# A change to a kernel

A Trainium2 kernel in raw Bass. Each change is traced through the code before it is run; then its result is given, and at the end why.

## The inputs

From the reference program:

~~~python
D_MODEL = 1024
BATCH = 1
SEQ = 512
DEPTH = 2
CHUNK = 64
Q_BLOCK = 128
DSA_Q_BLOCK = 64
ROPE_THETA = 10000.0
HEAD_DIM = 64
LN_EPS = 1e-5
DIFF_HEADS = 4
DIFF_V_DIM = 2 * HEAD_DIM
DSA_HEADS = 8
IDX_HEADS = 4
DSA_TOPK_MAX = 256
IDX_W_SCALE = (IDX_HEADS * HEAD_DIM) ** -0.5
FOX_HEADS = 8
N_BRANCH = 3
BRANCH_WIDTH = 512
N_EXPERTS = 32
N_GROUPS = 4
EXPERTS_PER_GROUP = N_EXPERTS // N_GROUPS
TOP_K = 2
D_EXPERT = 512
MOE_BLOCK = 128
DEEPNORM_ALPHA = (2 * DEPTH) ** 0.25
DEEPNORM_BETA = (8 * DEPTH) ** -0.25
DIFF_QK_WIDTH = DIFF_HEADS * 2 * HEAD_DIM
DIFF_V_WIDTH = DIFF_HEADS * DIFF_V_DIM
DSA_WIDTH = DSA_HEADS * HEAD_DIM
IDX_Q_WIDTH = IDX_HEADS * HEAD_DIM
FOX_WIDTH = FOX_HEADS * HEAD_DIM
IN_SPLITS = (DIFF_QK_WIDTH, DIFF_QK_WIDTH, DIFF_V_WIDTH,
             DSA_WIDTH, DSA_WIDTH, DSA_WIDTH,
             IDX_Q_WIDTH, HEAD_DIM, IDX_HEADS,
             FOX_WIDTH, FOX_WIDTH, FOX_WIDTH, FOX_HEADS,
             N_BRANCH * D_MODEL)
def setup_inputs(seed: int = 0) -> dict:
    key = jax.random.key(seed)
    ks = jax.random.split(key, 20)
    def nrm(k, shape, scale):
        return jax.random.normal(k, shape, jnp.float32) * scale
    x = nrm(ks[0], (BATCH, SEQ, D_MODEL), 1.0)
    offset = jax.random.randint(ks[1], (BATCH, 1), 0, SEQ, dtype=jnp.int32)
    positions = offset + jnp.arange(SEQ, dtype=jnp.int32)[None, :]
    return {
        'x': x,
        'positions': positions,
        'ln_in_g': 1.0 + nrm(ks[2], (D_MODEL,), 0.02),
        'ln_in_b': nrm(ks[3], (D_MODEL,), 0.02),
        'w_in': nrm(ks[4], (DEPTH, D_MODEL, IN_WIDTH), D_MODEL ** -0.5),
        'b_forget': 3.0 + nrm(ks[5], (DEPTH, FOX_HEADS), 0.5),
        'diff_lam': nrm(ks[6], (DEPTH, 4, HEAD_DIM), 0.1),
        'diff_norm_g': 1.0 + nrm(ks[7], (DEPTH, DIFF_V_DIM), 0.02),
        'w_br': nrm(ks[8], (DEPTH, N_BRANCH, BRANCH_WIDTH, D_MODEL),
                    BRANCH_WIDTH ** -0.5 * DEEPNORM_BETA),
        'w_o': nrm(ks[9], (DEPTH, D_MODEL, D_MODEL), D_MODEL ** -0.5 * DEEPNORM_BETA),
        'ln1_g': 1.0 + nrm(ks[10], (DEPTH, D_MODEL), 0.02),
        'ln1_b': nrm(ks[11], (DEPTH, D_MODEL), 0.02),
        'w_router': nrm(ks[12], (D_MODEL, N_EXPERTS), D_MODEL ** -0.5),
        'b_router': nrm(ks[13], (N_EXPERTS,), 0.01),
        'w_gate': nrm(ks[14], (DEPTH, N_EXPERTS, D_MODEL, D_EXPERT), D_MODEL ** -0.5),
        'w_up': nrm(ks[15], (DEPTH, N_EXPERTS, D_MODEL, D_EXPERT), D_MODEL ** -0.5),
        'w_down': nrm(ks[16], (DEPTH, N_EXPERTS, D_EXPERT, D_MODEL),
                      D_EXPERT ** -0.5 * DEEPNORM_BETA),
        'ln2_g': 1.0 + nrm(ks[17], (DEPTH, D_MODEL), 0.02),
        'ln2_b': nrm(ks[18], (DEPTH, D_MODEL), 0.02),
    }
def setup_inputs(seed=0):
    import zlib
    import numpy as np
    out = dict(_drawn_inputs(seed))
    spreads = {}
    factors = {'diff_norm_g': 3.552}
    for name, (base, spread) in spreads.items():
        noise = np.random.default_rng([zlib.crc32(name.encode()), seed]).standard_normal(out[name].shape)
        drawn = base * np.exp(spread * noise) if base else spread * noise
        out[name] = __import__('jax').numpy.asarray(drawn.astype(out[name].dtype))
    for name, factor in factors.items():
        out[name] = (out[name] * factor).astype(out[name].dtype)
    return out
~~~

## The kernel

This version passes the check below. Parts that the changes do not touch are left out, as marked.

~~~python
import math
from contextlib import ExitStack
import numpy as np
import concourse.bass as bass
from concourse import mybir
ALU = mybir.AluOpType
ACT = mybir.ActivationFunctionType
AX = mybir.AxisListType
F32 = mybir.dt.float32
BF16 = mybir.dt.bfloat16
I32 = mybir.dt.int32
F32R = mybir.dt.float32r
U32 = mybir.dt.uint32
P = 128
T = 512
NT = T // P
D = 1024
KD = D // P
DEPTH = 2
assert DEPTH == 2
HD = 64
# ... lines 22 to 35 left out
IDX_H = 4
W_IN = 8012
COL = dict(dq=0, dk=512, dv=1024, sq=1536, sk=2048, sv=2560, iq=3072, ik=3328, iw=3392,
           fq=3396, fk=3908, fv=4420, ff=4932, g=4940)
BRANCHES = ("f", "d", "s")
# ... lines 41 to 50 left out
NTURN = NEXP // EPT
# ... lines 52 to 70 left out
    def __init__(self, book, name, sem, turns=NTURN):
        self.book, self.sem, self.turns = book, sem, turns
# ... lines 73 to 75 left out
        book.live[name] = self.n
    def tick(self, key=None, by=1):
        s = self.book.scope
        self.n[s] += by
        if key is not None:
            self.marks[key] = (s, self.n[s])
        return by
# ... lines 83 to 96 left out
    def at(self, key, l=0, i=NTURN - 1):
        s, n = self.marks.get(key, ("pre", 0))
        return self.value(s, n, l, i)
# ... lines 100 to 105 left out
        self.totals, self.marks, self.live, self.where, self.scope = {}, {}, {}, {}, "pre"
# ... lines 107 to 114 left out
        self.read = read
def trunk(nc, book, ins, out):
# ... lines 117 to 122 left out
    with ExitStack() as ctx:
        def sb(name, shape, dt=F32):
            return ctx.enter_context(nc.sbuf_tensor(name, shape, dt))
        def signal(name, turns=NTURN):
            return Signal(book, name, ctx.enter_context(nc.semaphore(name)), turns)
        ps = ctx.enter_context(nc.psum_tensor("ps", [P, 8, 512], F32))
        bank = [Bank(book, b, ps[:, b, :], ctx.enter_context(nc.semaphore(f"bank{b}_full")),
                     ctx.enter_context(nc.semaphore(f"bank{b}_read"))) for b in range(8)]
# ... lines 131 to 139 left out
        ring = sb("ring", [P, RING, PIECE])
# ... lines 141 to 159 left out
        br = sb("br", [P, NEXP])
        b_f = sb("b_f", [P, 1])
# ... lines 162 to 164 left out
        iw = sb("iw", [P, NT, IDX_H])
# ... lines 166 to 176 left out
        iqT = scr[:, 6144:7168].rearrange("p (b t) -> p b t", t=T)
        ikT = scr[:, 7168:7680]
# ... lines 179 to 184 left out
        z_turned = [scr[:, 14336:14848], scr[:, 14848:15360]]
# ... lines 186 to 193 left out
        ffx, ffe = scr[0:8, 15360:15872], scr[0:8, 15872:16384]
# ... lines 195 to 213 left out
        iwT = scr[0:IDX_H, 5120:5632]
# ... lines 215 to 264 left out
        small_land = signal("small_land")
# ... lines 266 to 269 left out
        hi_ready = signal("hi_ready")
        lo_ready = signal("lo_ready")
# ... lines 272 to 276 left out
        moments_ready = signal("moments_ready")
        iwT_ready = signal("iwT_ready")
        rstd_ready = signal("rstd_ready")
        h_ready = signal("h_ready")
# ... lines 281 to 286 stand in the diff
        lam_exp = signal("lam_exp")
        cum_ready = signal("cum_ready")
        keep_ready = signal("keep_ready")
        max_ready = signal("max_ready")
# ... lines 291 to 331 left out
        pieces = ["idx"]
        for b in BRANCHES:
            pieces += [b + "q", b + "k", b + "v", b + "g0", b + "g1", b + "br"]
        pieces += ["wo0", "wo1"]
        in_slot = {name: n % MRING for n, name in enumerate(pieces)}
        slots = [ring[:, s, :] for s in range(RING)]
        slots += [xslot[:, 0, :], xslot[:, 1, :], scr[:, 0:PIECE], wslot[:, :], scr[:, PIECE:2 * PIECE],
# ... lines 339 to 352 stand in the diff
        def unit_part(part, name, q):
            k, c = raw_unit(name, q).shape[1:]
            return part[:, unit_no[name, q] % 2, 0:k * c].rearrange("p (k c) -> p k c", c=c)
        def wo_raw(half, k):
            return cols(in_slot[f"wo{half}"])[:, k, :]
        def wo_lo(half, k):
            return ring_r[:, in_slot[f"wo{half}"], k * 512:(k + 1) * 512]
# ... lines 360 to 365 left out
            return cols(in_slot[br + "br"], KB)[:, k, :]
        def wbr_hi(k):
            return spare_r[:, k * D:(k + 1) * D]
        def wbr_lo(br, k):
# ... lines 370 to 376 stand in the diff
                return ("g", name[0], 4 * int(name[2]) + q)
            return (name, q)
        def wait_unit_used(eng, name, q, l):
            key = unit_end(name, q)
            if key is None:
                eng.wait_ge(unit_used.sem, unit_used.at((name, q), l))
            else:
                b = book.where.get(key, 0)
                eng.wait_ge(bank[b].full.sem, bank[b].full.at(key, l))
        last_reader = {"wo0": ("m", NT - 1, 0), "wo1": ("m", NT - 1, 1)}
        for b in BRANCHES:
            last_reader[b + "br"] = ("br", b, KD - 1)
        PIECES = [(0, 0), (0, 1)] + [p_ for e in range(1, EPT - 1) for p_ in ((e, 0), (e, 1), (e - 1, 2))]
        PIECES += [(EPT - 2, 2)] + [(EPT - 1, m) for m in range(3)]
        piece_no = {p_: n for n, p_ in enumerate(PIECES)}
# ... lines 392 to 409 left out
        def half_rows(q):
            return slice(64 * q, 64 * q + 64)
        with nc.Block() as block:
            def over_load(sp, one, j, b):
# ... lines 414 to 416 left out
                for s, w in enumerate((w_gate, w_up, w_down)):
                    src = w[one, bass.ds(e, 1)].rearrange("o q p c -> p (o q c)")
                    sp.dma_start(ring[:, s, :], src).then_inc(over_w.sem, over_w.tick(by=16))
# ... lines 420 to 439 left out
                book.scope = "tail"
                eng.reg_add(blocks_before[eng.engine], blocks_before[eng.engine], n_over)
            @block.sync
            def _(sp):
# ... lines 444 to 452 stand in the diff
                    sp.dma_start(turns[half_rows(q), :].bitcast(I32), positions[0, two(q)].partition_broadcast(64)).then_inc(
                        pos_land.sem, pos_land.tick("all", 16))
                sp.dma_start(cf[:, :], c_f32).then_inc(cf_land.sem, cf_land.tick("all", 16))
                for t in range(NT):
                    sp.dma_start(h[:, t, :], x[0, tok(t), :]).then_inc(x_land[t].sem, x_land[t].tick("x", 16))
                for src, dst in ((ln_in_g, ln_params["ln0"][0]), (ln_in_b, ln_params["ln0"][1])):
                    sp.dma_start(dst, src.partition_broadcast(P)).then_inc(ln0_land.sem, ln0_land.tick("ln0", 16))
                index_weights(slice(0, 1), "idx pre")
                for src, dst in ((c_bf16, cb[:, :]),
                                 (w_router.rearrange("(k p) e -> p k e", p=P), wr[:, :].rearrange("p (k e) -> p k e", e=NEXP)),
                                 (b_router.partition_broadcast(P), br[:, :])):
                    sp.dma_start(dst, src).then_inc(const_land.sem, const_land.tick("all", 16))
                count_blocks(sp)
                with sp.Fori(0, DEPTH) as l:
                    book.scope = "layer"
                    one = bass.ds(l, 1)
                    def multiplied(key, i=NTURN - 1):
                        b = book.where.get(key, 0)
                        sp.wait_ge(bank[b].full.sem, bank[b].full.at(key, l, i))
                        alone(sp)
                    def released(name):
# ... lines 474 to 480 stand in the diff
                            continue
                        s = in_slot[name]
                        if n == MRING:
                            sp.wait_ge(h_ready.sem, h_ready.start(l))
                            alone(sp)
                            for src, dst in (
                                    (b_forget[one, :].rearrange("o c -> c o"), b_f[FFT:FFT + 8, :]),
                                    (diff_lam[one].rearrange("o a d -> (o a d)").partition_broadcast(P),
                                     lamv[:, :, :].rearrange("p a d -> p (a d)")),
                                    (c_lam[one, :].rearrange("o c -> (o c)").partition_broadcast(P), laminit[:, :]),
                                    (diff_norm_g[one, :].rearrange("o c -> (o c)").partition_broadcast(P), norm_g[:, :])):
                                sp.dma_start(dst, src).then_inc(small_land.sem, small_land.tick("all", 16))
                        if n >= MRING:
                            released(pieces[n - MRING])
                        if name[1:] == "br":
                            parts = [(w_br[one, WBR[name[0]]].rearrange("o (k p) c -> p (o k) c", p=P), cols(s, KB))]
                        elif name[:2] == "wo":
                            c = int(name[2]) * BW
                            parts = [(w_o[one, :, c:c + BW].rearrange("o (k p) c -> p (o k) c", p=P), cols(s))]
# ... lines 500 to 502 left out
                        for src, dst in parts:
                            sp.dma_start(dst, src).then_inc(land[s].sem, land[s].tick(name, 16))
                    def expert_piece(n, key, cuts=1):
                        e, m = PIECES[n]
                        s, e = expert_slot(e, m), slice(e, e + 1)
                        src = (w_gate, w_up, w_down)[m][one, e].rearrange("o q p c -> p (o q c)")
                        for q in range(cuts):
                            part = slice(q * PIECE // cuts, (q + 1) * PIECE // cuts)
                            sp.dma_start(slots[s][:, part], src[:, part]).then_inc(land[s].sem, land[s].tick(key, 16))
# ... lines 512 to 514 left out
                    for n in range(XRING):
# ... lines 516 to 522 left out
                        elif s == H_SLOT:
                            multiplied("router")
                            sp.wait_ge(rows_written.sem, rows_written.at("all", l))
# ... lines 526 to 539 left out
                    for q in range(4):
                        cut = slice(q * UNIT, (q + 1) * UNIT)
                        for w, s in ((w_gate, gate_s), (w_up, up_s)):
                            sp.dma_start(s[:, cut], w[one, last].rearrange("o q p c -> p (o q c)")[:, cut]).then_inc(
                                last_gu[q].sem, last_gu[q].tick("gu", 16))
                    used(piece_ahead(3 * EPT - 1))
                    for q in range(4):
                        cut = slice(q * UNIT, (q + 1) * UNIT)
                        sp.dma_start(down_s[:, cut], w_down[one, last].rearrange("o q p c -> p (o q c)")[:, cut]).then_inc(
                            last_down[q].sem, last_down[q].tick("down", 16))
                    used(LN_LAST)
                    for src, dst in zip((ln2_g, ln2_b), ln_params["ln2"]):
                        sp.dma_start(dst, src[one, :].rearrange("o c -> (o c)").partition_broadcast(P)).then_inc(
# ... lines 553 to 579 left out
            def _(pe):
                mm = nc.tensor.matmul
                turn = {"pj": 0}
                def free(b, l=0, i=0):
                    pe.wait_ge(bank[b].read, bank[b].full.now(l, i))
                def filled(ins, b, key):
                    book.where[key] = b
                    ins.then_inc(bank[b].full.sem, bank[b].full.tick(key))
                def in_sbuf(b, key, l=0, i=NTURN - 1):
                    pe.wait_ge(bank[b].read, bank[b].full.at(key, l, i))
# ... lines 590 to 607 left out
                def split_product(out, a, b, first, last):
                    mm(out, a[0], b[1], start=first, stop=False)
                    mm(out, a[1], b[0], start=False, stop=False)
                    return mm(out, a[0], b[0], start=False, stop=last)
                def unit(name, q, l):
                    pe.wait_ge(lo_ready.sem, lo_ready.start(l) if unit_no[name, q] < 2 else lo_ready.at((name, q), l))
                    parts = [unit_part(part, name, q) for part in (w_hi, w_lo)]
                    return lambda k, c=slice(None): [part[:, k, c] for part in parts]
                def hT(k, c=slice(None)):
                    return hT_hi[:, k, c], hT_lo[:, k, c]
                def project(key, l, name, q, b=None):
                    if b is None:
                        b = turn["pj"] % 4
                        turn["pj"] += 1
                    w = unit(name, q, l)
                    free(b, l)
                    for k in range(KD):
                        ins = split_product(bank[b].t, w(k), hT(k), k == 0, k == KD - 1)
                    filled(ins, b, key)
                def projected(keys, l, name, first=0):
                    for n, key in enumerate(keys):
# ... lines 629 to 644 stand in the diff
                            alone(pe)
                            free(6, l)
                            alone(pe)
                            for u in range(NT):
                                ins = nc.tensor.transpose(bank[6].t[:, u * IDX_H:(u + 1) * IDX_H], iwT[:, tok(u)],
                                                          ident[0:IDX_H, 0:IDX_H])
                            filled(ins, 6, "iw")
                        for hd in range(IDX_H):
                            free(hd, l)
                            rows = slice(HD * (hd % 2), HD * (hd % 2) + HD)
                            ins = mm(bank[hd].t[:, 0:width(t)], iqT[rows, hd // 2, tok(t)],
                                     ikT[rows, 0:width(t)], start=True, stop=True)
                            filled(ins, hd, ("logit", t, hd))
                    turn["pj"] = 0
                def queries_keys_values(br, l):
                    for what in "qk":
                        name = br + what
                        projected([(name, n) for n in range(KB)], l, name, int(name == "fq"))
# ... lines 663 to 677 left out
                def attention(br, l):
                    if br == "f":
                        pe.wait_ge(cum_ready.sem, cum_ready.at("cum", l))
                    else:
                        pe.wait_ge(roped.sem, roped.at((br + "k", KB - 1), l))
# ... lines 683 to 749 left out
                        filled(nc.tensor.transpose(bank[b].t[:, 0:P], onorm[n % 2], ident), b, ("on", n))
# ... lines 751 to 964 left out
                pe.wait_ge(cf_land.sem, cf_land.at("all"))
                transpose_h("ln0")
                pe.wait_ge(const_land.sem, const_land.at("all"))
                for b in range(4, 8):
                    pe.sem_inc(bank[b].full.sem, bank[b].full.tick())
                    pe.sem_inc(bank[b].read, 1)
                pe.sem_inc(over_y.sem, over_y.tick())
                count_blocks(pe)
                with pe.Fori(0, DEPTH) as l:
                    book.scope = "layer"
                    for b in range(4):
                        pe.wait_ge(bank[b].read, bank[b].full.now(l))
# ... lines 977 to 988 left out
                    for b in range(8):
                        pe.wait_ge(bank[b].read, bank[b].full.now(l))
# ... lines 991 to 998 left out
            def _(act):
                rope_n = [0]
                split = [0]
                def filled(b, key, l=0, i=NTURN - 1):
                    act.wait_ge(bank[b].full.sem, bank[b].full.at(key, l, i))
                def in_sbuf(b, key, l=0, i=NTURN - 1):
                    act.wait_ge(bank[b].read, bank[b].full.at(key, l, i))
                def copy(dst, b, src, scale=1.0):
                    nc.scalar.activation(dst, src, ACT.Copy, scale=scale).then_inc(bank[b].read, 1)
                def take_hT(key, l=0, tiles=range(NT)):
                    for t in tiles:
                        for half in range(2):
                            b = h_bank(key, t, half)
                            filled(b, (key, t, half), l)
                            nc.scalar.activation(hT_hi[:, 4 * half:4 * half + 4, tok(t)], bank[b].t.rearrange(
                                "p (k c) -> p k c", c=P), ACT.Copy).then_inc(hT_hi_ready.sem,
                                                                            hT_hi_ready.tick((key, t, half)))
                def split_to(last, l):
                    while split[0] <= unit_no[last]:
                        name, q = units[split[0]]
                        s = in_slot[name]
                        act.wait_ge(land[s].sem, land[s].start(l) if name == "idx" else land[s].at(name, l))
                        if split[0] >= 2:
                            wait_unit_used(act, *units[split[0] - 2], l)
                        nc.scalar.activation(unit_part(w_hi, name, q), raw_unit(name, q), ACT.Copy).then_inc(
                            hi_ready.sem, hi_ready.tick((name, q)))
                        split[0] += 1
                def split_first(when, l=0):
                    s = in_slot["idx"]
                    for q in range(2):
                        act.wait_ge(land[s].sem, land[s].at("idx " + when, l))
                        nc.scalar.activation(unit_part(w_hi, "idx", q), raw_unit("idx", q), ACT.Copy).then_inc(
                            hi_ready.sem, hi_ready.tick((when, q)))
                def take_z(key, l, scale=1.0, after=None):
                    r = rope_n[0]
                    rope_n[0] += 1
                    b = book.where.get(key, 0)
                    filled(b, key, l)
                    if r >= 2:
                        act.wait_ge(roped.sem, roped.at(("n", r - 2), l))
                    nc.scalar.activation(z[r % 2], bank[b].t, ACT.Copy, scale=scale).then_inc(
                        z_ready.sem, z_ready.tick(r))
                    for p0 in range(0, P, 32):
# ... lines 1042 to 1047 stand in the diff
                    copy(dst, b, bank[b].t, sc)
                def exponents(l):
                    act.wait_ge(lam_prod.sem, lam_prod.at("lam", l))
                    nc.scalar.activation(lamw[:, 4:6], lamw[:, 2:4], ACT.Exp).then_inc(lam_exp.sem, lam_exp.tick("lam"))
# ... lines 1052 to 1056 left out
                def take_projections(br, l):
                    if br != "f":
                        for c in (KD - 2, KD - 1):
                            before = BRANCHES[BRANCHES.index(br) - 1]
                            in_sbuf(c % 4, ("br", before, c), l)
                    for what in "qk":
                        for n in range(KB):
                            key = (br + what, n)
                            split_to(units[unit_no[key] + 2], l)
# ... lines 1066 to 1081 left out
                def round_branch_weight(br, k, l):
                    s = in_slot[br + "br"]
                    act.wait_ge(land[s].sem, land[s].at(br + "br", l))
                    nc.scalar.activation(wbr_hi(k), wbr_raw(br, k), ACT.Copy).then_inc(
                        wbr_rounded.sem, wbr_rounded.tick((br, k)))
                def round_heads(br, m, b):
                    nc.scalar.activation(oT_hi[:, m // NT, tok(tile_of(m))], bank[b].t[:, 0:P], ACT.Copy).then_inc(
                        o_rounded.sem, o_rounded.tick((br, m)))
                def attention(br, l):
                    first = unit_no[br + "g0", 0]
                    for n in range(NSTEP + 4):
                        if n < NSTEP:
# ... lines 1094 to 1098 left out
                            for j in range(2):
                                b = 2 * (n % 2) + j
                                nc.scalar.activation(pbuf[:, n % 2, j, 0:W], bank[b].t[:, 0:W], ACT.Exp,
                                                     bias=neg_max[n % 2][:, j:j + 1],
                                                     accum_out=psum_row[n % 2][:, j:j + 1]).then_inc(bank[b].read, 1)
# ... lines 1104 to 1140 left out
                def output_parts(l):
                    def round_weight(half, k):
                        name = f"wo{half}"
                        act.wait_ge(land[in_slot[name]].sem, land[in_slot[name]].at(name, l))
                        nc.scalar.activation(wo_hi(half, k), wo_raw(half, k), ACT.Copy).then_inc(
                            wo_rounded.sem, wo_rounded.tick((half, k)))
                    round_weight(0, 0)
                    for c in range(KD):
                        act.wait_ge(y_summed.sem, y_summed.at(c, l))
                        nc.scalar.activation(y_hi[:, c, :], y_sum, ACT.Copy).then_inc(
                            y_rounded.sem, y_rounded.tick(c))
                        if c + 1 < KD:
# ... lines 1153 to 1159 left out
                for table, angle in ((cos, angle_c), (sin, angle_s)):
                    for q in range(2):
                        for g in range(2):
                            ins = nc.scalar.activation(table[half_rows(g), two(q)], angle[half_rows(q), :], ACT.Sin)
                ins.then_inc(act_seq.sem, act_seq.tick("trig"))
                count_blocks(act)
                with act.Fori(0, DEPTH) as l:
                    book.scope = "layer"
# ... lines 1168 to 1177 stand in the diff
                        for hd in range(IDX_H):
                            filled(hd, ("logit", t, hd), l)
                            if m >= 2:
                                act.wait_ge(dve_seq.sem, dve_seq.at(("weighed", m - 2), l))
                            nc.scalar.activation(relu[m % 2][:, 0:width(t)], bank[hd].t[:, 0:width(t)],
                                                 ACT.Relu).then_inc(bank[hd].read, 1)
# ... lines 1184 to 1189 left out
                    for t in range(NT):
# ... lines 1191 to 1195 left out
                        if t == NT - 2:
# ... lines 1197 to 1200 left out
                            nc.scalar.activation(aff[:, 0:NT - 1, :], bank[6].t[:, 0:(NT - 1) * NEXP].rearrange(
                                "p (t e) -> p t e", e=NEXP), ACT.Sigmoid).then_inc(bank[6].read, 1)
# ... lines 1203 to 1240 left out
            def _(dve):
# ... lines 1242 to 1246 left out
                def filled(b, key, l=0, i=NTURN - 1):
                    dve.wait_ge(bank[b].full.sem, bank[b].full.at(key, l, i))
                def in_sbuf(b, key, l=0, i=NTURN - 1):
                    dve.wait_ge(bank[b].read, bank[b].full.at(key, l, i))
                def split_to(last, l):
                    while split[0] <= unit_no[last]:
                        name, q = units[split[0]]
                        dve.wait_ge(hi_ready.sem, hi_ready.at((name, q), l))
                        V.tensor_tensor(unit_part(w_lo, name, q), raw_unit(name, q),
                                        unit_part(w_hi, name, q).bitcast(F32), ALU.subtract).then_inc(
                            lo_ready.sem, lo_ready.tick((name, q)))
                        split[0] += 1
                def take_hT(key, t, l):
                    for half in range(2):
                        b = h_bank(key, t, half)
                        dst = slice(4 * half, 4 * half + 4), tok(t)
                        dve.wait_ge(hT_hi_ready.sem, hT_hi_ready.at((key, t, half), l))
                        V.tensor_tensor(hT_lo[:, dst[0], dst[1]], bank[b].t.rearrange("p (k c) -> p k c", c=P),
                                        hT_hi[:, dst[0], dst[1]].bitcast(F32), ALU.subtract).then_inc(bank[b].read, 1)
                def split_first(when, l=0):
                    for q in range(2):
                        dve.wait_ge(hi_ready.sem, hi_ready.at((when, q), l))
                        V.tensor_tensor(unit_part(w_lo, "idx", q), raw_unit("idx", q),
                                        unit_part(w_hi, "idx", q).bitcast(F32), ALU.subtract).then_inc(
                            lo_ready.sem, lo_ready.tick((when, q)))
# ... lines 1272 to 1274 left out
                def moments_done(key, t, l):
# ... lines 1276 to 1280 left out
                    V.tensor_scalar(lameps[:, t:t + 1], moments[:, t, 1:2], EPS, None, ALU.add).then_inc(
                        moments_ready.sem, moments_ready.tick((key, t)))
                def normalise(key, t, l):
# ... lines 1284 to 1286 left out
                    if key == "ln2":
                        for half in range(2):
                            b, cut = c_bank(t, half), slice(half * 512, (half + 1) * 512)
                            V.scalar_tensor_tensor(h[:, t, cut], bank[b].t, moments[:, t, 0:1], ln_params[key][0][:, cut],
                                                   ALU.subtract, ALU.mult).then_inc(bank[b].read, 1)
# ... lines 1292 to 1297 left out
                    V.scalar_tensor_tensor(h[:, t, :], h[:, t, :], rstd[:, t:t + 1], ln_params[key][1],
                                           ALU.mult, ALU.add).then_inc(h_ready.sem, h_ready.tick((key, t)))
# ... lines 1300 to 1333 left out
                                if t == NT + 2:
                                    split_first("next", l)
                                take_hT("ln2", t - 3, l)
                def rope(r, key, src_key, dst, l):
# ... lines 1338 to 1344 stand in the diff
                    dve.wait_ge(roped.sem, roped.now(l))
                def index_scores(l):
                    m = 0
                    for t in range(1, NT):
                        W = width(t)
                        for hd in range(IDX_H):
                            in_sbuf(hd, ("logit", t, hd), l)
                            w1 = iw[:, t, hd:hd + 1]
                            if hd == 0:
                                ins = V.tensor_scalar(score[t], relu[m % 2][:, 0:W], w1, None, ALU.mult)
                            else:
                                ins = V.scalar_tensor_tensor(score[t], relu[m % 2][:, 0:W], w1, score[t], ALU.mult,
                                                             ALU.add)
                            link(ins, l, key=("weighed", m))
# ... lines 1359 to 1365 stand in the diff
                    dve.wait_ge(ffl_ready.sem, ffl_ready.at("ffl", l))
                    link(V.scalar_tensor_tensor(ffx, ffx, 0.0, ffe, ALU.min, ALU.subtract), l)
                    link(V.memset(c_parts, 0.0), l)
                    link(V.tensor_tensor_scan(cT, zeros[0:8, 0:1].to_broadcast([8, T]), ffx, 0.0, ALU.add, ALU.add), l)
# ... lines 1370 to 1394 left out
                def attention(br, l):
# ... lines 1396 to 1403 left out
                    def normalise(n):
# ... lines 1405 to 1411 left out
                        if br == "d":
                            link(V.tensor_tensor(rcl[n % 2], r[:, 1:2], neg_lam, ALU.mult), l)
                            link(V.tensor_scalar(pb[1], pb[1], rcl[n % 2], None, ALU.mult), l)
                            V.scalar_tensor_tensor(pb[0], pb[0], r[:, 0:1], pb[1], ALU.mult, ALU.add).then_inc(
# ... lines 1416 to 1420 left out
                    def take_probs(n):
# ... lines 1422 to 1425 left out
                        V.tensor_copy(ptb[:, n % 2, 512:512 + W], bank[5].t[:, 0:W]).then_inc(bank[5].read, 1)
                    def head_norm(n):
# ... lines 1428 to 1430 left out
                        V.scalar_tensor_tensor(onorm[n % 2], bank[b].t[:, 0:P], rms[n % 2], norm_g[:, :], ALU.mult,
                                               ALU.mult).then_inc(bank[b].read, 1)
                    def low_heads(m):
# ... lines 1434 to 1436 left out
                        V.tensor_tensor(oT_lo[:, at[0], at[1]], bank[b].t[:, 0:P], oT_hi[:, at[0], at[1]].bitcast(F32),
                                        ALU.subtract).then_inc(bank[b].read, 1)
# ... lines 1439 to 1458 left out
                def last_sum(br, l):
# ... lines 1460 to 1467 left out
                    for c in range(KD):
# ... lines 1469 to 1471 left out
                        V.tensor_tensor(last_prod, gate[:, c, :], bank[b].t, ALU.mult).then_inc(bank[b].read, 1)
# ... lines 1473 to 1476 left out
                        V.tensor_tensor(y_sum, yT[:, c, :], last_prod, ALU.add).then_inc(
# ... lines 1478 to 1483 left out
                def gated_sum(br, l):
                    first = unit_no[br + "g0", 0]
                    for c in range(KD):
# ... lines 1487 to 1491 left out
                        dst = yT[:, c, :] if br == BRANCHES[0] else prod
                        V.tensor_tensor(dst, gate[:, c, :], bank[b].t, ALU.mult).then_inc(bank[b].read, 1)
                        in_sbuf(b, ("br", br, c), l)
                        if br != BRANCHES[0]:
                            V.tensor_tensor(yT[:, c, :], yT[:, c, :], prod, ALU.add).then_inc(
# ... lines 1497 to 1500 left out
                def mixer_half(t, half, l):
                    filled(4 + t, ("m", t, half), l)
                    hh = h[:, t, half * 512:(half + 1) * 512]
                    V.scalar_tensor_tensor(hh, hh, ALPHA, bank[4 + t].t, ALU.mult, ALU.add).then_inc(
                        bank[4 + t].read, 1)
                    in_sbuf(4 + t, ("m", t, half), l)
                def route(l):
# ... lines 1508 to 1511 left out
                    def choose(a, b):
# ... lines 1513 to 1544 left out
                        V.tensor_tensor(both[:, a:b], hot[:, 0, a:b], hot[:, 1, a:b], ALU.add).then_inc(
# ... lines 1546 to 1561 left out
                    V.tensor_scalar(ovc, bank[5].t[:, P:P + NEXP], -0.5 - 0.5 * C, 1.0 / C, ALU.add, ALU.mult).then_inc(
# ... lines 1563 to 1567 left out
                    V.scalar_tensor_tensor(first_idx, bank[4].t[:, 0:1], half_less, first_empty, ALU.add, ALU.add).then_inc(
# ... lines 1569 to 1614 left out
                def indices(l):
# ... lines 1616 to 1619 left out
                    V.scalar_tensor_tensor(y_at, at, half_less, empty, ALU.add, ALU.add).then_inc(bank[5].read, 1)
                    in_sbuf(5, "places", l)
                    V.tensor_tensor(x_idx, y_at, second, ALU.add).then_inc(index_ready.sem, index_ready.tick("x"))
# ... lines 1623 to 1632 left out
                dve.wait_ge(act_seq.sem, act_seq.at("trig"))
                dve.wait_ge(const_land.sem, const_land.at("all"))
                dve.wait_ge(pool_seq.sem, pool_seq.at("zeros"))
                count_blocks(dve)
# ... lines 1637 to 1653 stand in the diff
                    in_sbuf(6, "iw", l)
                    index_scores(l)
                    for m in range(12):
                        split_to(units[unit_no["fq", 2] + m], l)
                        if m == 0:
                            dve.wait_ge(small_land.sem, small_land.at("all", l))
                            pairs = lamv[:, :, :].rearrange("p (a b) d -> p a b d", b=2)
                            link(V.tensor_tensor(pairs[:, :, 0, :], pairs[:, :, 0, :], pairs[:, :, 1, :], ALU.mult), l)
                            V.tensor_reduce(lamw[:, 2:4], pairs[:, :, 0, :], AX.X, ALU.add).then_inc(
# ... lines 1663 to 1669 left out
                    for br_ in BRANCHES:
                        if br_ != "f":
                            for what, dst in (("q", qT), ("k", kT)):
# ... lines 1673 to 1687 left out
                    def rows(e, i=0):
                        n = e % 2
                        filled(n, ("x", e), l, i)
                        V.tensor_copy(xT[n], bank[n].t.rearrange("p (k c) -> p k c", c=C)).then_inc(bank[n].read, 1)
# ... lines 1692 to 1694 left out
                    with dve.Fori(0, NTURN) as i:
                        book.scope = "pair"
                        def hidden(e):
# ... lines 1698 to 1700 left out
                            V.tensor_tensor(hid[n], act_g[n], bank[b].t[C:2 * C, :], ALU.mult).then_inc(bank[b].read, 1)
# ... lines 1702 to 1734 left out
            def _(pool):
# ... lines 1736 to 1748 left out
                def over_column(now, idx, j, step, b):
                    G.tensor_copy(now, idx[:, bass.ds(j + NEXP, 1)]).then_inc(over_col.sem, over_col.tick())
# ... lines 1751 to 1772 left out
                pool.wait_ge(pos_land.sem, pos_land.at("all"))
                alone(pool)
                angle(G.tensor_copy(angle_s, turns.bitcast(I32)))
                pool.wait_ge(cf_land.sem, cf_land.at("all"))
# ... lines 1777 to 1791 left out
                pool.wait_ge(const_land.sem, const_land.at("all"))
                alone(pool)
                count_blocks(pool)
                with pool.Fori(0, DEPTH) as l:
                    book.scope = "layer"
                    for n in range(NSTEP):
                        pool.wait_ge(ssq_ready.sem, ssq_ready.at(n, l))
                        alone(pool)
                        G.tensor_scalar(rms_t[n % 2], ssq[n % 2], 1.0 / P, EPS, ALU.mult, ALU.add).then_inc(
# ... lines 1801 to 1810 left out
                    for t in range(NT):
# ... lines 1812 to 1814 left out
                        pool.dma_start(h_rows.rearrange("(t a) c -> t (a c)", a=2)[tok(t), :], h[:, t, :]).then_inc(
                            rows_written.sem, rows_written.tick("all", 16))
                    pool.wait_ge(rows_written.sem, rows_written.at("all", l))
                    alone(pool)
                    pool.wait_ge(bank[4].read, bank[4].full.at("first", l))
# ... lines 1820 to 1824 left out
                    with pool.Fori(0, NTURN) as i:
# ... lines 1826 to 1831 left out
                        def store(e):
                            n = e % 2
                            pool.wait_ge(bank[6 + n].read, bank[6 + n].full.at(("y", e), l, i))
# ... lines 1835 to 1898 left out
    book = Book()
# ... lines 1900 to 1909 left out
~~~

## The check

Each version is built for the chip and then run in the instruction-level simulator with its race detector on. The run must end, and the outputs must be finite and agree with the reference within bounds. A version can fail by a data race, a semaphore race, a deadlock, NaN or inf, wrong values, a read of memory that it has not written, or a refusal by the build. The simulator fills memory that was never written with NaN and refuses most reads of bytes that still belong to an earlier tile.

## Change 1, to the kernel above

~~~diff
--- before.py
+++ after.py
@@ -281,6 +281,7 @@
         angle_ready = signal("angle_ready")
         roped = signal("roped")
         z_ready = signal("z_ready")
+        keys_turned = signal("keys_turned")
         ffe_ready = signal("ffe_ready")
         ffl_ready = signal("ffl_ready")
         lam_prod = signal("lam_prod")
@@ -339,14 +340,15 @@
                   scr[:, 2 * PIECE:3 * PIECE], h.rearrange("p t d -> p (t d)"), spare[:, :]]
         def cols(slot, k0=KD):
             return slots[slot].rearrange("p (k c) -> p k c", k=k0)
-        IDX_W, IWT, FFT = 424, 32, 64
+        IDX_W, KEY_W, IWT, FFT = 360, 104, 64, 96
         idx_cols = ring[:, in_slot["idx"], 0:KD * IDX_W].rearrange("p (k c) -> p k c", c=IDX_W)
-        units = [(name, q) for name in pieces if name[1:] != "br" and name[:2] != "wo" for q in range(4)]
+        units = [(name, q) for name in pieces if name[1:] != "br" and name[:2] != "wo"
+                 for q in range(3 if name == "idx" else 4)]
         unit_no = {unit: n for n, unit in enumerate(units)}
         def raw_unit(name, q):
             w = cols(in_slot[name])
             if name == "idx":
-                return idx_cols[:, :, q * P:(q + 1) * P] if q < 3 else idx_cols[:, :, 352:IDX_W]
+                return idx_cols[:, :, (q - 1) * P:q * P] if q else idx_cols[:, :, 2 * P:IDX_W]
             if name[1:] == "v":
                 return w[:, 2 * q:2 * q + 2, :]
             return w[:, :, q * P:(q + 1) * P]
@@ -370,7 +372,7 @@
             return ring_r[:, in_slot[br + "br"], k * D:(k + 1) * D]
         def unit_end(name, q):
             if name == "idx":
-                return ("iq0", "iq1", "ik", "iwff")[q]
+                return ("ik", "iq0", "iq1")[q]
             if name[1:] == "v" and q < 3:
                 return None
             if name[1] == "g":
@@ -444,9 +446,8 @@
                 book.scope = "pre"
                 def index_weights(one, key):
                     s = in_slot["idx"]
-                    for src, dst in ((w_in[one, :, COL["iq"]:COL["iw"]], idx_cols[:, :, 0:320]),
-                                     (w_in[one, :, COL["ik"]:COL["iw"] + 32], idx_cols[:, :, 320:416]),
-                                     (w_in[one, :, COL["ff"]:COL["ff"] + 8], idx_cols[:, :, 416:424])):
+                    for src, dst in ((w_in[one, :, COL["iq"]:COL["iw"] + 32], idx_cols[:, :, 0:352]),
+                                     (w_in[one, :, COL["ff"]:COL["ff"] + 8], idx_cols[:, :, 352:IDX_W])):
                         sp.dma_start(dst, src.rearrange("o (k p) c -> p (o k) c", p=P)).then_inc(
                             land[s].sem, land[s].tick(key, 16))
                 for q in range(2):
@@ -474,7 +475,7 @@
                         if name in last_reader:
                             multiplied(last_reader[name])
                         else:
-                            sp.wait_ge(lo_ready.sem, lo_ready.at((name, 3), l))
+                            sp.wait_ge(lo_ready.sem, lo_ready.at((name, 2 if name == "idx" else 3), l))
                             alone(sp)
                     for n, name in enumerate(pieces):
                         if name == "idx":
@@ -629,16 +630,17 @@
                         if n >= first:
                             project(key, l, name, n)
                 def index_logits(l):
-                    projected(["iq0", "iq1", "ik"], l, "idx")
-                    w = unit("idx", 3, l)
+                    w = unit("idx", 0, l)
                     b = turn["pj"] % 4
                     turn["pj"] += 1
                     free(b, l)
                     for k in range(KD):
-                        ins = split_product(bank[b].t[0:IDX_W - 352, :], w(k), hT(k), k == 0, k == KD - 1)
-                    filled(ins, b, "iwff")
+                        ins = split_product(bank[b].t[0:KEY_W, :], w(k), hT(k), k == 0, k == KD - 1)
+                    filled(ins, b, "ik")
+                    for q, key in ((1, "iq0"), (2, "iq1")):
+                        project(key, l, "idx", q)
                     project(("fq", 0), l, "fq", 0, 4)
-                    pe.wait_ge(roped.sem, roped.at("ik", l))
+                    pe.wait_ge(roped.sem, roped.at("iq1", l))
                     for t in range(1, NT):
                         if t == 2:
                             pe.wait_ge(iwT_ready.sem, iwT_ready.at("iwT", l))
@@ -1042,6 +1044,18 @@
                         ins = nc.scalar.activation(z_turned[r % 2][p0:p0 + 32, :], bank[b].t[p0 ^ 32:(p0 ^ 32) + 32, :],
                                                    ACT.Copy, scale=scale)
                     ins.then_inc(bank[b].read, 1)
+                def take_keys(l):
+                    r = rope_n[0]
+                    rope_n[0] += 1
+                    b = book.where.get("ik", 0)
+                    filled(b, "ik", l)
+                    for g in range(2):
+                        ins = nc.scalar.activation(z[r % 2][half_rows(g), :], bank[b].t[half_rows(0), :], ACT.Copy)
+                    ins.then_inc(z_ready.sem, z_ready.tick(r))
+                    for p0 in range(0, P, 32):
+                        at = (p0 % HD) ^ 32
+                        ins = nc.scalar.activation(z_turned[r % 2][p0:p0 + 32, :], bank[b].t[at:at + 32, :], ACT.Copy)
+                    ins.then_inc(keys_turned.sem, keys_turned.tick("ik"))
                 def plain(key, dst, l, sc):
                     b = book.where.get(key, 0)
                     filled(b, key, l)
@@ -1168,10 +1182,11 @@
                     rope_n[0] = 0
                     act.wait_ge(h_ready.sem, h_ready.start(l))
                     split[0] = 2
-                    for n, key in enumerate(("iq0", "iq1", "ik")):
-                        split_to(("idx", min(n + 2, 3)), l)
+                    split_to(units[2], l)
+                    take_keys(l)
+                    for n, key in enumerate(("iq0", "iq1")):
+                        split_to(units[n + 3], l)
                         take_z(key, l)
-                    split_to(("fq", 1), l)
                     plain(("fq", 0), qT[:, 0, :], l, SCALE)
                     m = 0
                     for t in range(1, NT):
@@ -1338,7 +1353,10 @@
                     zb = book.where.get(src_key, 0)
                     dve.wait_ge(z_ready.sem, z_ready.at(r, l))
                     V.tensor_tensor(r1, z[r % 2], cos, ALU.mult).then_inc(dve_seq.sem, dve_seq.tick())
-                    in_sbuf(zb, src_key, l)
+                    if key == "ik":
+                        dve.wait_ge(keys_turned.sem, keys_turned.at("ik", l))
+                    else:
+                        in_sbuf(zb, src_key, l)
                     link(V.tensor_tensor(r2, z_turned[r % 2], sin, ALU.mult), l)
                     V.tensor_tensor(dst, r1, r2, ALU.add).then_inc(roped.sem, roped.tick(("n", r)))
                     roped.marks[key] = roped.marks[("n", r)]
@@ -1359,7 +1377,7 @@
                             m += 1
                         link(V.tensor_tensor(score[t][:, t * P:W], score[t][:, t * P:W], chunk_mask, ALU.add), l)
                 def forget_parts(l):
-                    in_sbuf(book.where.get("iwff", 0), "iwff", l)
+                    in_sbuf(book.where.get("ik", 0), "ik", l)
                     V.scalar_tensor_tensor(ffe, ffx, -1.0, ffx, ALU.mult, ALU.min).then_inc(
                         ffe_ready.sem, ffe_ready.tick("ffe"))
                 def forget_sums(l):
@@ -1637,17 +1655,16 @@
                 with dve.Fori(0, DEPTH) as l:
                     book.scope = "layer"
                     split[0] = 2
-                    for r, (key, dst) in enumerate((("iq0", iqT[:, 0, :]), ("iq1", iqT[:, 1, :]), ("ik", ikT))):
+                    b_iw = book.where.get("ik", 0)
+                    for r, (key, dst) in enumerate((("ik", ikT), ("iq0", iqT[:, 0, :]), ("iq1", iqT[:, 1, :]))):
                         split_to(units[r + 2], l)
                         rope(r, key, key, dst, l)
-                    split_to(("fq", 1), l)
-                    b_iw = book.where.get("iwff", 0)
-                    filled(b_iw, "iwff", l)
-                    V.tensor_scalar(iwT, bank[b_iw].t[IWT:IWT + IDX_H, :], (IDX_H * HD) ** -0.5, None,
-                                    ALU.mult).then_inc(iwT_ready.sem, iwT_ready.tick("iwT"))
-                    dve.wait_ge(small_land.sem, small_land.at("all", l))
-                    V.tensor_scalar(ffx, bank[b_iw].t[FFT:FFT + 8, :], b_f[FFT:FFT + 8, 0:1], None, ALU.add).then_inc(
-                        bank[b_iw].read, 1)
+                        if key == "iq0":
+                            V.tensor_scalar(iwT, bank[b_iw].t[IWT:IWT + IDX_H, :], (IDX_H * HD) ** -0.5, None,
+                                            ALU.mult).then_inc(iwT_ready.sem, iwT_ready.tick("iwT"))
+                            dve.wait_ge(small_land.sem, small_land.at("all", l))
+                            V.tensor_scalar(ffx, bank[b_iw].t[FFT:FFT + 8, :], b_f[FFT:FFT + 8, 0:1], None,
+                                            ALU.add).then_inc(bank[b_iw].read, 1)
                     filled(6, "iw", l)
                     V.tensor_copy(iw[:, :, :], bank[6].t[:, 0:NT * IDX_H].rearrange("p (t c) -> p t c", c=IDX_H)).then_inc(
                         bank[6].read, 1)
~~~

### Trace

1. Hunks in order.
 - Signal `keys_turned`: one more semaphore.
 - Layout constants: `IDX_W, KEY_W, IWT, FFT = 360, 104, 64, 96`; "idx" drops from 4 units to 3; `raw_unit` puts the keys unit first.
 - `unit_end` becomes ("ik", "iq0", "iq1").
 - `index_weights`: two DMAs instead of three.
 - `released`: mark ("idx", 2).
 - PE `index_logits`: keys, index weights and forget columns in one 104-row product, then iq0, iq1; the wait becomes `roped.at("iq1", l)`.
 - ACT `take_keys`, and the new order in the layer body.
 - DVE `rope` waits on `keys_turned` for "ik"; `forget_parts` waits on "ik"; the layer body reads iwT and ffx after rope iq0.

2. Do the columns land where they are read? `COL["iq"]:COL["iw"] + 32` is 3072 to 3424, 352 columns, into `0:352`: iq at 0..255, ik at 256..319, iw at 320..323, 28 spare. ff goes to 352..359. Unit 0 is `idx_cols[:, :, 2 * P:IDX_W]`, columns 256..359, so 104 wide. Output rows are ik 0..63, iw 64..67, ff 96..103, matching IWT=64 and FFT=96. Units 1 and 2 give 0:128 and 128:256. `b_f[FFT:FFT + 8, :]` is loaded by SP under the same constant. Unit 0's part needs 8·104 = 832 elements, less than the 1024 of a full unit; idx_cols needs 2880 of the slot. Layout agrees.

3. Is the new product legal? M=104 columns, N=512, one bank, output starting at partition 0. Rows 104..127 are written by nobody in this group, and the reads are 0:64, 64:68 and 96:104, all inside what was written. `start` is set at k=0 only, so accumulation is one group per bank.

4. Double-buffered weight halves. Unit numbers are now idx 0,1,2, fq 3..6, with halves by `% 2`. `split_first` fills units 0 and 1 as before, now ik and iq0; PE takes them at `lo_ready.start(l)`.
 - ACT `split_to(units[2])` overwrites half 0 after `wait_unit_used` on unit 0, key "ik", which PE fills first.
 - `units[3]` = fq0 overwrites half 1 after "iq0"; `units[4]` = fq1 overwrites half 0 after "iq1".
 DVE's subtraction for each follows `hi_ready`, hence follows the same wait. All keys in `unit_end` are those PE actually fills. The old trailing `split_to(("fq", 1))` is replaced by `units[4]`, which is fq1 now, so the later `unit_no["fq", 2] + m` loop starts at the next unit.

5. Could the reordered chain form a cycle? PE: ik (units ready from the previous split), iq0, then iq1 waits lo of unit 2. ACT makes hi of unit 2 after "ik" is full; DVE makes lo of unit 2 at r=0 before any rope. PE then does iq1. fq0 waits lo of unit 3: ACT splits it after "iq0" is full, following `take_keys`, which needs only "ik"; DVE makes it at r=1 after rope ik. For fq1, ACT waits "iq1" full, independent of fq0. Then `take_z("iq1")` at r=2 waits `roped` ("n", 0), the ik rope, which DVE has reached already. Every wait points backwards.

6. `small_land` is now waited on before rope iq1 on DVE. Could SP need something later? At `n == MRING` SP waits `h_ready.start(l)` and issues the small DMAs before `released(pieces[n - MRING])`. That released wait is on ("idx", 2), made by DVE at r=0, before the moved wait. The loads before MRING do not call `released`; lines 500 to 502 are left out. No printed line closes a loop.

7. `take_keys` numerically. r=0. z rows 0..63 and 64..127 both take bank rows 0..63; z_ready is on the second copy. z_turned: p0=0 takes 32..63, p0=32 takes 0..31, p0=64 gives (0)^32=32, p0=96 gives (32)^32=0. That is z[p^32] for the duplicated keys, equal to what the second copied ik column block produced before. Sections start at 0, 32, 64 or 96, reading PSUM and writing SBUF, permitted for ScalarE. ScalarE's queue is strict FIFO, as the Trainium skill states in its PSUM page; the increment sits on the last copy of each group. That relies on the earlier copies being finished then, the same dependence `take_z` places on its last copy before DVE reads all four parts.

8. No r>=2 guard in `take_keys`: r is 0 after `rope_n[0] = 0`, and `act.wait_ge(h_ready.sem, h_ready.start(l))` orders it behind the previous layer's end, where DVE has long finished its ropes and ticked h_ready after them.

9. Who releases the "ik" bank? One fill, and now only one read increment, DVE's ffx `.then_inc(bank[b_iw].read, 1)`. `take_keys` gives none. Is ffx after ACT's reads? Rope ik on DVE waits `keys_turned.at("ik", l)` before r2, and ffx follows in the same queue. So PE's `free(0, l)` for the first logit sees both ACT and DVE done: ACT's copies precede the tick of `keys_turned`, which precedes ffx. The next increment of that bank's read is ACT's Relu after PE refills it, so two engines never increment unordered.

10. Collision in the bank, ACT against DVE: the iwT and ffx reads come after `keys_turned`, so ACT has left it. The removed `filled(b_iw, "iwff")` is covered: ACT waited on `filled(b, "ik", l)` before raising `keys_turned`. PE is in other banks meanwhile: iq0, iq1 and bank 4. iwT precedes ffx in DVE's queue and both read; the release on ffx comes after the earlier read on that in-order engine.

11. ffx operands: PSUM start 96, pointer scalar b_f at 96, output partitions 0..7. One PSUM tensor input and one SBUF scalar, fp32, legal. iwT reads 64..67 and writes 0..3. `forget_parts` waits "ik" in_sbuf, which is exactly ffx's increment, so ffx is landed before ffe reads it.

12. iwT and ffx are written one rope earlier. iwT is scr 5120:5632 and ffx 15360:15872; iqT, ikT (6144:7680) and z_turned (14336:15360) are clear. The places of z, r1 and r2 are left out, so an overlap cannot be excluded there; no printed line suggests one.

13. `roped.at("iq1")` is the last of the three ropes, so it covers ik too. Logits read `ikT[rows]` in both halves, both written by a full 128-row add. The DMA count change only lowers the `land` total, and waits are computed from the marks and the totals. Leftover "iwff" names: none in the printed lines. The number of semaphores in use cannot be totalled from the printed lines; one is added.

14. Weighing: no fault found in the printed lines. The riskiest new access is DVE's read of the "ik" bank with the sole release on ffx, closed by `dve.wait_ge(keys_turned.sem, keys_turned.at("ik", l))`. The residue is hidden scratch placement and semaphore count. The forecast is that it passes.

Verdict before the run: it passes the check (chance of passing: 87 in 100).

### Result

The version passed the check. It also gave the right result on a Trainium2 chip.

## Why change 1 passed

A near version failed with a data race:

~~~text
RaceCondition: Single-core race (core 0)
WRITE(ring) without proper synchronization with prior op READ(ring) which is DVE instruction #31, but this WRITE is only synchronized with DVE instructions through #28. The current op is SDMA packets on HWDGE queue of SP (qSPDynamicHW) engines 0,1,2,3,4,5,6,7,8,9,10,11,12,13,14,15 (#20 on engine 0).
Prior Instruction I-9443 : DVE TensorTensor wait:S[hi_ready]>=1 out=[dt.float32r@w_lo_set:[[2048, 128], [1, 832]]] in=[dt.float32@ring_set+256:[[16384, 128], [360, 8], [1, 104]], dt.float32@w_hi_set:[[2048, 128], [1, 832]]] op=AluOpType.subtract  update:S[lo_ready]++1
[cut]
~~~

From that version to this one:

~~~diff
--- before.py
+++ after.py
@@ -476,5 +476,5 @@
                             multiplied(last_reader[name])
                         else:
-                            sp.wait_ge(lo_ready.sem, lo_ready.at((name, 3), l))
+                            sp.wait_ge(lo_ready.sem, lo_ready.at((name, 2 if name == "idx" else 3), l))
                             alone(sp)
                     for n, name in enumerate(pieces):
~~~

The easiest break is the refill of the "idx" ring slot. This change cuts "idx" to three units (`range(3 if name == "idx" else 4)`), so no printed code ticks `lo_ready` under ("idx", 3) any more. `at` answers an unknown key without error: `self.marks.get(key, ("pre", 0))`, a count of zero. A wait left on ("idx", 3) therefore no longer covers the subtracts.

The near version differs in that one line. Its message names DVE #31: it reads `ring_set+256` with `[360, 8]` and `[1, 104]`, the key unit `idx_cols[:, :, 2 * P:IDX_W]`, and raises `lo_ready`. The writer on SP is synchronised with DVE only through #28. It is likely the load that follows `released(pieces[n - MRING])` at `n == MRING`, where the released piece is "idx"; the message does not name the piece.

Here `lo_ready.at((name, 2 if name == "idx" else 3), l)` names the last unit that DVE subtracts from that slot. DVE makes it in `split_to(units[r + 2], l)` at r=0, after the subtracts of units 0 and 1 on the same semaphore, so the refill waits for all three reads. The rule comes from the code (`marks.get`) and the message.

The trace in hindsight. The forecast was right. Steps 4 to 10 close the halves, the new order and the "ik" bank soundly. Step 6 met the deciding wait, "on ("idx", 2), made by DVE at r=0", but asked only whether it could deadlock; it did not ask whether the mark covers every read of the slot, or what a missing mark would do. Recounted: 3424, 352, 832, 2880, the halves and the banks agree. Steps 6, 12 and 13 left doubts to unprinted lines: the loads before MRING, the places of z, r1 and r2, and the semaphore total. The simulator pass settles these for the build and the checker, and the stated chip run gave the right result.

To carry over. When a change renumbers the units of a piece, look up every wait that names a unit by number: where the lookup falls back to zero for an unknown key, a stale number removes the ordering silently, so check that the mark is that of the last reader.
